# A change to a kernel

A Trainium2 kernel in raw Bass. Each change is traced through the code before it is run; then its result is given, and at the end why.

## The inputs

From the reference program:

~~~python
D_MODEL = 1024
BATCH = 1
SEQ = 512
DEPTH = 1
PLE_DIM = 256
MLA_HEADS = 4
QK_NOPE_DIM = 128
QK_ROPE_DIM = 64
QK_HEAD_DIM = QK_NOPE_DIM + QK_ROPE_DIM
V_HEAD_DIM = 128
Q_LORA_RANK = 256
KV_LORA_RANK = 128
ROPE_THETA = 10000.0
MLA_WIDTH = MLA_HEADS * V_HEAD_DIM
Q_BLOCK = 128
MLSTM_HEADS = 4
MLSTM_HEAD_DIM = 128
MLSTM_WIDTH = MLSTM_HEADS * MLSTM_HEAD_DIM
CONV_WIDTH = 4
CHUNK = 64
D_MIX = MLA_WIDTH + MLSTM_WIDTH
IN_SIZES = (Q_LORA_RANK, KV_LORA_RANK, QK_ROPE_DIM, MLSTM_WIDTH, MLSTM_WIDTH, MLSTM_WIDTH, MLSTM_WIDTH, MLSTM_HEADS, MLSTM_HEADS)
D_IN = sum(IN_SIZES)
D_FF = ((8 * D_MODEL + 3 * 256 - 1) // (3 * 256)) * 256
EPS = 1e-6
DIFF_HEADS = 4
DIFF_HEAD_DIM = 64
DIFF_WIDTH = DIFF_HEADS * 2 * DIFF_HEAD_DIM
FOX_HEADS = 8
FOX_HEAD_DIM = 64
FOX_WIDTH = FOX_HEADS * FOX_HEAD_DIM
MIX_WIDTH = DIFF_WIDTH + FOX_WIDTH
IN_COLS = 3 * DIFF_WIDTH + 3 * FOX_WIDTH + FOX_HEADS
D_FF_2 = 4 * D_MODEL
N_BUCKETS = 32
MAX_DISTANCE = 128
NEG = -1e30
def setup_inputs(seed=0):
    out = dict(first_inputs(seed))
    for name, value in second_inputs(seed + 1).items():
        if name != "x":
            out[name + "_2"] = value
    return out
def setup_inputs(seed=0):
    import zlib
    import numpy as np
    out = dict(_drawn_inputs(seed))
    spreads = {}
    factors = {'q_norm': 4.841,
     'kv_norm': 2.756,
     'conv_b': 14.835,
     'gate_bias_i': 200.0,
     'b_f_2': 48.032,
     'lam_q1_2': 200.0,
     'lam_k1_2': 4.229,
     'lam_q2_2': 120.336,
     'lam_k2_2': 21.592,
     'subln_g_2': 2.743,
     'mlstm_norm': 5.226}
    for name, (base, spread) in spreads.items():
        noise = np.random.default_rng([zlib.crc32(name.encode()), seed]).standard_normal(out[name].shape)
        drawn = base * np.exp(spread * noise) if base else spread * noise
        out[name] = __import__('jax').numpy.asarray(drawn.astype(out[name].dtype))
    for name, factor in factors.items():
        out[name] = (out[name] * factor).astype(out[name].dtype)
    return out
~~~

## The kernel

This version passes the check below. Parts that the changes do not touch are left out, as marked.

~~~python
import math
from contextlib import ExitStack
import numpy as np
import concourse.bass as bass
from concourse import mybir
F32 = mybir.dt.float32
F32R = mybir.dt.float32r
I32 = mybir.dt.int32
ALU = mybir.AluOpType
ACT = mybir.ActivationFunctionType
AXIS_X = mybir.AxisListType.X
P = 128
S = 512
ST = S // P
# ... lines 15 to 19 left out
ML_H, ML_D, ML_W, TAPS = 4, 128, 512, 4
# ... lines 21 to 29 left out
GATE_F_ROW = 32
DF_H, DF_D, FX_H, FX_D = 4, 64, 8, 64
# ... lines 32 to 45 left out
CONV = [f"m{c}{h}" for h in range(ML_H) for c in "qk"]
# ... lines 47 to 66 left out
    return slabs[m] + 1
COLS, NCOLS = {}, 0
for _name, _n in [("attn_pre_norm", 8), ("attn_post_norm", 8), ("ffn_pre_norm", 8), ("ffn_post_norm", 8),
# ... lines 70 to 76 stand in the diff
         + [("attn_post", KD, KD), ("attn_post_b", 2, 1), ("ffn_pre", KD, KD - 1), ("ffn_post", KD, KD + 1), ("pre_2", KD, KD - 1)]
         + [("df", DF_H, 0)]
         + [("post_2", KD, KD), ("post_2_b", 4, 3), ("mlp_pre_2", KD, KD - 1), ("mlp_post_2", KD, KD), ("mlp_post_2_b", 1, 0)])
NORM_NO, SQ0, ADD0, RSTD0 = {}, {}, {}, {}
_sq = _add = NRSTD = 0
for _n, (_name, _t, _a) in enumerate(NORMS):
    NORM_NO[_name], SQ0[_name], ADD0[_name] = _n, _sq, _add
# ... lines 84 to 94 left out
EARLY, LATE = slice(0, S // 2), slice(S // 2, S)
PARTS = (EARLY, LATE)
def token_tiles(name):
    return range(ST // 2, ST) if name.endswith("_b") else range(ST // 2) if name in HALVED else range(ST)
# ... lines 99 to 105 stand in the diff
          + ["ncum"] + [f"fv{t}" for t in range(ST)] + ["fq2", "fk2", "fq3", "fk3"])
SPLIT_NO = {name: n for n, name in enumerate(SPLITS)}
# ... lines 108 to 114 stand in the diff
    for a in PASSES[g]:
        if v < HEADS[a] * ST:
# ... lines 117 to 152 left out
SCORE0, EXP0, UNIT0, HEAD0 = {}, {}, {}, {}
# ... lines 154 to 163 left out
LAG_T, LAG_LO, LAG_PV = ({g: lag + (g == "fx") for g in PASSES} for lag in (3, 4, 5))
LAG_HEAD = {a: LAG_PV[g] + ST for g in PASSES for a in PASSES[g]}
LAG_TAIL = {g: LAG_PV[g] + 1 for g in PASSES}
DF_SPREAD_BANKS = (0, 1, 5, 7)
CONVERT_AHEAD = {1: 7, 2: 8, 3: 9, 5: 10, 7: 11, 9: 12}
# ... lines 169 to 179 stand in the diff
HALF = P // 2
def df_tiles(h):
    first = SET + 6 * (h % 2)
# ... lines 183 to 193 left out
    h = int(key[2])
    return (df_tiles(h) if key[0] == "d" else FX_TILES[h])["low"]
# ... lines 196 to 206 stand in the diff
def at_head(a, step, lag):
    first = 0
    for other in PASSES[a] if a in PASSES else PASSES["first"]:
        if other == a:
            break
# ... lines 212 to 220 stand in the diff
    uses, freed = {}, {}
    def use(key, bank, full, free, turns=1, step=0):
        uses[key] = (bank, freed.get(bank), full)
        freed[bank] = (free[0], free[1] + (turns - 1) * step)
    def slab(name, n=0):
        return (sem.slab_used, SLAB0[name] + n + 1)
    def split(name):
        return (sem.operand_lo, SPLIT_NO[name] + 1)
    def stat(name, used, value, bank_of=STAT_BANK):
        n = NORM_NO[name]
        use(("stat", name), bank_of, (sem.stat_ready, n + 1), (sem.root_done, n + 1))
        use(("spread", name), bank_of, (sem.spread_ready, n + 1), (used, value))
    def fill(key):
# ... lines 234 to 240 left out
        elif key in EXPANDED:
# ... lines 242 to 244 left out
        elif key == "mlstat":
            use(("stat", "ml"), STAT_BANK, (sem.stat_ready, NORM_NO["ml"] + 1), (sem.ml_mean, 1))
        elif key[:6] == "mlnorm":
            h = int(key[6])
            filled = (sem.spread_ready, NORM_NO["ml"] + 1) if h == ML_H - 1 else (sem.ml_spread, h + 1)
# ... lines 250 to 252 left out
    def attention(g):
# ... lines 254 to 256 left out
        for v in range(units_of(g)):
            a, u = unit_at(g, v)
# ... lines 259 to 276 stand in the diff
                n = HEAD0[a] + u // ST
                free = {"ml": (sem.ml_kept, u // ST + 1), "df": (sem.ctx_read, u // ST + 1),
                        "fx": (sem.ctx_summed, u // ST + 1) if u // ST < FX_H - 1 else (sem.mix_lo, FX_SPLIT[FX_H - 1] + 1)}
                use(("ctx", a, u // ST), CTX_BANKS[a][u // ST % len(CTX_BANKS[a])], (sem.ctx_ready, (UNIT0[a] + u + 1) // 2), free.get(a, (sem.mix_lo, n + 1)))
# ... lines 281 to 291 left out
    for n, name in enumerate(DENSE):
        if n == 1:
            stat("cq", sem.rank_scaled, 2)
            stat("ckv", sem.rank_scaled, 3, 4)
        taken = (sem.gate_in, n // 3 + 1) if name[1] == "o" else (sem.conv_in, CONV.index(name) + 1)
        use(name, (1, 2, 3, 5, 6, 0, 1, 2, 3, 0, 6, 5)[n], slab(name), taken)
    use("gate_cols", 4, (sem.gate_cols_ready, 1), (sem.gate_cols_done, 1))
    use("bias", STAT_BANK, (sem.bias_ready, 1), (sem.bias_row, 1))
# ... lines 300 to 312 left out
        use(("first", "glu", i), i, (sem.group_done, 1), glu_free(i))
# ... lines 314 to 332 left out
    use(("stat", "df"), STAT_BANK, (sem.stat_ready, n + 1), (sem.root_done, n + 1))
    for t in range(ST):
        use(f"fv{t}", (2, 6, 3, 4)[t], slab("fv", 3), split(f"fv{t}"))
    for h in range(DF_H):
        filled = (sem.spread_ready, n + 1) if h == DF_H - 1 else (sem.df_spread, h + 1)
        use(("spread", f"df{h}"), DF_SPREAD_BANKS[h], filled, (sem.head_normed, ML_H + h + 1))
# ... lines 339 to 353 left out
                use(("first", "up", i), (0, 1, 4, 5)[i], (sem.group_done, 2), (sem.relu_done, i + 1))
# ... lines 355 to 368 left out
class Semaphores:
    def __init__(self, new):
# ... lines 371 to 376 left out
        self.square_loaded = new("square_loaded")
        self.square_cast = new("square_cast")
# ... lines 379 to 385 left out
        self.stat_ready = new("stat_ready")
# ... lines 387 to 403 left out
        self.r_done = new("r_done")
# ... lines 405 to 408 left out
        self.operand_hi = new("operand_hi")
        self.operand_lo = new("operand_lo")
        self.out_gate = new("out_gate")
        self.gate_in = new("gate_in")
        self.score_ready = new("score_ready")
        self.negmax_done = new("negmax_done")
        self.exp_done = new("exp_done")
        self.gated = new("gated")
# ... lines 417 to 475 left out
        self.part_done = new("part_done")
        self.group_done = new("group_done")
# ... lines 478 to 488 stand in the diff
        h_sb = sb("residual", [P, KD, S], F32)
        u_at = nc.sbuf_base
        u_hi, u_lo = sb("u_hi", [P, KD, S], F32R), sb("u_lo", [P, KD, S], F32R)
        arena_at = nc.sbuf_base
        arena = sb("arena", [P, ARENA, S], F32R)
        part = nc.alloc_sbuf_tensor_at("part", [P, KD, S], F32, offset=u_at + -u_at % 32)
        early = nc.alloc_sbuf_tensor_at("early", [P, SET, S], F32, offset=arena_at + -arena_at % 32)
# ... lines 496 to 498 left out
        tiles = sb("tiles", [P, NTILES, S], F32)
# ... lines 500 to 503 left out
        square = sb("square", [P, 3, P], F32)
# ... lines 505 to 513 left out
        neg_m, exp_m = small[:, 0:ML_H * ST], small[:, ML_H * ST:2 * ML_H * ST]
# ... lines 515 to 518 left out
        ident_r, mask_r, flip_r = (square_r[:, n] for n in range(3))
        def t(n):
            return tiles[:, n]
        def ar(n):
            return arena[:, n]
        def col(name, n=0):
            return cols[:, COLS[name] + n:COLS[name] + n + 1]
        sem = Semaphores(lambda name: ctx.enter_context(nc.semaphore(name)))
        uses = plan_psum(sem)
        aside_loaded = [ctx.enter_context(nc.semaphore(f"aside_loaded{n}")) for n in range(GROUP)]
        slab_loaded = [ctx.enter_context(nc.semaphore(f"slab_loaded{n}")) for n in range(2)]
        key_twice = [ctx.enter_context(nc.semaphore(f"key_twice{h}")) for h in range(DF_H)]
# ... lines 531 to 536 stand in the diff
            eng.wait_ge(filled, at(value, it, step))
            return bank[b]
        onehot, rel_bias = tiles[64:64 + BUCKETS, PROB], tiles[64:64 + BUCKETS, PROB + 1, 0:DF_H]
        bias_rows = tiles[0:DF_H, SSUM]
        def bias_tile(part, h):
            flat = arena[:, BIAS:BIAS + 4].rearrange("p t n -> p (t n)")
# ... lines 543 to 559 left out
        def exp_slot(a, v, j):
            if a == "ml":
                return (2 * v) % 4
            if a == "df":
                return (2 * v + j) % 8
            return v % 4
        def aside(s, low):
            first = FIRST_AT + s % GROUP * 4 + 2 * low
            return arena[:, first:first + 2].rearrange("p t n -> p (t n)")
# ... lines 569 to 574 stand in the diff
            return tiles[:, SQ + n % 2]
        def fx_values(j):
            return arena[:, VH + 2 * j:VH + 2 * j + 2].rearrange("p t n -> p (t n)")
# ... lines 578 to 593 left out
        def _(sp):
# ... lines 595 to 610 left out
            def twice(h):
                sp.wait_ge(sem.operand_lo, SPLIT_NO[f"dk{h}"] + 1)
                for j in range(2):
                    own, other = head_rows(j), head_rows(1 - j)
                    for tile in (df_tiles(h)["k"][j], df_tiles(h)["low"][j]):
                        sp.dma_start(arena[other, tile].bitcast(F32), arena[own, tile].bitcast(F32)).then_inc(key_twice[h], 16)
            def fox_query(p):
                sp.wait_ge(sem.operand_hi, SPLIT_NO[f"fq{p}"] + 1)
                for j in range(2):
                    own = head_rows(j)
                    sp.dma_start(arena[own, FX_TILES[p]["one"][j]].bitcast(F32), arena[own, FX_TILES[p]["q"][j]].bitcast(F32)).then_inc(fox_query_set[p], 16)
            def fox_key(p):
                sp.wait_ge(sem.operand_hi, SPLIT_NO[f"fk{p}"] + 1)
                for j in range(2):
                    own, other = head_rows(j), head_rows(1 - j)
                    sp.dma_start(arena[other, FX_TILES[p]["k"][j]].bitcast(F32), arena[own, FX_TILES[p]["k"][j]].bitcast(F32)).then_inc(fox_key_set[p], 16)
            def fox_rows():
                sp.wait_ge(sem.operand_lo, SPLIT_NO["ncum"] + 1)
                for h in range(FX_H):
                    other = head_rows(1 - h % 2)
                    sp.dma_start(arena[other, FX_TILES[h // 2]["low"][h % 2]].bitcast(F32), forget_rows[other, :].bitcast(F32)).then_inc(fox_rows_set[h], 16)
            def load_aside(name, scores):
                sp.wait_ge(sem.score_ready, scores)
# ... lines 634 to 673 left out
        def _(pool):
            pool.dma_start(square[:], square_in).then_inc(sem.square_loaded, 16)
            pool.dma_start(onehot, onehot_in).then_inc(sem.onehot_loaded, 16)
            pool.dma_start(rel_bias, relb_in).then_inc(sem.onehot_loaded, 16)
            def sum_of_squares(name):
                for k in range(1, KD):
                    pool.wait_ge(sem.sq_done, SQ0[name] + k + 1)
                    if k > 1:
                        pool.wait_ge(sem.ssum_done, ADD0[name] + k - 1)
# ... lines 683 to 688 stand in the diff
            for h in GATE_TANH.values():
                pool.wait_ge(sem.out_tanh, h - 1)
                nc.gpsimd.tensor_scalar(t(MO + h), t(MO + h), 1.0, 0.5, ALU.add, ALU.mult).then_inc(sem.out_gate, 1)
# ... lines 692 to 699 left out
            def picked(p):
                pool.wait_ge(sem.operand_hi, SPLIT_NO[f"fq{p}"] + 1)
# ... lines 702 to 707 left out
            for name, part_ in (("mlp_post_2", EARLY), ("mlp_post_2_b", LATE)):
                for k in BY_POOL[name]:
                    pool.wait_ge(sem.y_scaled, Y0[name] + k + 1)
                    nc.gpsimd.tensor_tensor(h_sb[:, k, part_], h_sb[:, k, part_], tiles[:, k, part_], ALU.add).then_inc(sem.pool_added, 1)
            pool.wait_ge(sem.bias_loaded, 16)
        @block.tensor
        def _(pe):
            def claim(key):
                b, before, _ = uses[key]
                if before:
                    pe.wait_ge(*before)
                return bank[b]
            def three(o, ws, xs, first, last):
                pe.matmul(o, ws[0], xs[0], start=first, stop=False)
                pe.matmul(o, ws[0], xs[1], start=False, stop=False)
                return pe.matmul(o, ws[1], xs[0], start=False, stop=last)
# ... lines 724 to 733 left out
            def pair(hi, lo, rows=slice(0, P), cols_=slice(0, S)):
                return arena[rows, hi, cols_], arena[rows, lo, cols_]
# ... lines 736 to 840 left out
                    pe.wait_ge(sem.mix_lo, HEAD0["df"] + DF_H)
# ... lines 842 to 863 left out
            def attention(g, score, values, fill=projection):
                units, unit0 = units_of(g), UNIT0[PASSES[g][0]]
                for step in range(units + LAG_TAIL[g]):
                    v = step - LAG_T[g]
                    if 0 <= v < units:
# ... lines 869 to 871 left out
                        if a == "ml":
                            pe.wait_ge(sem.gated, n + 1)
# ... lines 874 to 883 left out
                    if 0 <= v < units and v % 2:
# ... lines 885 to 890 left out
                        rows = head_rows(0) if a == "fx" and h == FX_H - 1 else slice(0, P)
# ... lines 892 to 924 left out
            pe.wait_ge(sem.square_loaded, 16)
# ... lines 926 to 931 left out
            for n, name in enumerate(DENSE):
# ... lines 933 to 939 left out
                elif n == 8:
                    o = claim("gate_cols")
                    pe.wait_ge(sem.gate_scanned, 1)
                    for c in range(2):
                        for i in range(ST):
                            at_ = (c * ST + i) * ML_H
                            last = pe.transpose(o[:, at_:at_ + ML_H], tiles[0:ML_H, TMP + c, i * P:(i + 1) * P], square[0:ML_H, 0, 0:ML_H])
                    last.then_inc(sem.gate_cols_ready, 1)
                    pe.wait_ge(sem.onehot_loaded, 32)
                    pe.matmul(claim("bias")[0:DF_H, :], rel_bias, onehot, start=True, stop=True).then_inc(sem.bias_ready, 1)
# ... lines 950 to 965 stand in the diff
                for h in range(4):
                    pe.wait_ge(sem.sq_done, SQ0[name] + h + 1)
                    for i in range(ST):
                        last = summed(o, h * ST + i, squares(h)[:, i * P:(i + 1) * P], True, True)
                    last.then_inc(sem.stat_ready if h == 3 else done, 1)
# ... lines 971 to 978 left out
            def expansion(key):
                name, first = EXPANSION_SLAB[key], EXPANSION_BLOCK[key]
                slot = arrived(name)
                if key[0] == "q":
                    pe.wait_ge(sem.operand_lo, SPLIT_NO["cq1"] + 1)
                    last = features(key, slot, first, [rank(0), rank(1)])
                else:
                    pe.wait_ge(sem.operand_lo, SPLIT_NO["ckv"] + 1)
# ... lines 987 to 992 left out
            def first_fill(key, first, end):
                if key in EXPANDED:
                    expansion(key)
                elif key == "mlstat":
                    head_stats("ml", lambda h: early[:, ML_SQ[h]], sem.ml_stat)
                elif key[:6] == "mlnorm":
                    if key == "mlnorm0":
                        pe.wait_ge(sem.rstd_done, NORM_NO["ml"] + 1)
                    head_spread("ml", int(key[6]), sem.ml_spread)
                elif key[:4] == "out1":
# ... lines 1003 to 1008 left out
                    o = bank[uses[("out1", m, 0)][0]]
                    for k in range(first, end):
                        three(o[:, :], slab(0, out_slot(OUT1, m), k), pair(MIX_HI + k, MIX_LO + k), k == 4, False)
                else:
                    projection(key, first, end)
# ... lines 1014 to 1019 stand in the diff
                for keys in (A_KPE_H, A_KPE_L):
                    pe.matmul(o[:, 0:w], arena[:, A_QPE[h], i * P:w], arena[:, keys, 0:w], start=False, stop=False)
                pe.matmul(o[:, i * P:w], ident_r, mask_r, start=False, stop=True).then_inc(sem.score_ready, 1)
            def ml_values(h, j):
                return pair(VH + j, VL + j, cols_=slice(h * P, (h + 1) * P))
# ... lines 1025 to 1044 left out
            for m in range(KD - 2):
                out1(m, 0, slice(0, S)).then_inc(sem.slab_used, 1)
# ... lines 1047 to 1093 left out
            pe.wait_ge(sem.operand_lo, SPLIT_NO["p1"] + 1)
# ... lines 1095 to 1138 left out
                head_stats("df", lambda h: t(SQ + h % 2), sem.df_stat)
            def df_spreads():
                pe.wait_ge(sem.rstd_done, NORM_NO["df"] + 1)
                for h in range(DF_H):
                    head_spread("df", h, sem.df_spread)
# ... lines 1144 to 1197 left out
            for half in range(2):
# ... lines 1199 to 1219 left out
                def down(it, tiles_=range(2), half=half):
                    for i in tiles_:
                        o = None
                        for n in range(2):
                            slot = arrived(f"down_{half}", 2 * i + n, it, 4)
                            if n == 0:
                                key = ("down", half, i)
                                free = sem.half_copied if half == 0 else sem.half_added
# ... lines 1228 to 1262 left out
        def _(act):
# ... lines 1264 to 1276 left out
            def operand_hi(name, dst, src, scale=1.0):
                nc.scalar.activation(dst, src, ACT.Copy, scale=scale).then_inc(sem.operand_hi, 1)
            def stacked_hi(name, pair_, src, scale=1.0):
                for j in range(2):
                    own = head_rows(j)
                    ins = nc.scalar.activation(arena[own, pair_[j]], src[own, :], ACT.Copy, scale=scale)
# ... lines 1283 to 1324 left out
            def tokens_hi(name, dst, norm=None):
                if norm:
                    act.wait_ge(sem.rstd_done, NORM_NO[norm] + 1)
                for i in range(ST):
                    operand_hi(None, ar(dst + i), full(act, f"{name}{i}")[:, :], rstds[:, RSTD0[norm], i:i + 1] if norm else 1.0)
            def attention(g, softmax, head, filled=None, convert=None, contexts=None):
                units, unit0 = units_of(g), UNIT0[PASSES[g][0]]
                for step in range(units + LAG_TAIL[g]):
# ... lines 1333 to 1340 left out
                    if 0 <= v < units:
                        a, n = unit_at(g, v)
                        if a == "mla" and n < 4:
                            act.wait_ge(sem.gated, ML_H * ST - (n == 0))
# ... lines 1345 to 1371 left out
            def softmax_exp(a):
                def run(n, h, i, j):
# ... lines 1374 to 1377 left out
                    nc.scalar.activation(tiles[:, PROB + exp_slot(a, n, j), 0:w], o[:, 0:w], ACT.Exp, bias=negmax[:, e:e + 1],
                                         accum_out=rowsum[:, e:e + 1]).then_inc(sem.exp_done, 1)
# ... lines 1380 to 1385 left out
            pre_hi(0, lambda k: act.wait_ge(x_loaded[k], 16), SLAB0["mv"], "attn_pre", "attn_pre_norm")
# ... lines 1387 to 1390 left out
            nc.scalar.activation(lam_exp[:, :], full(act, "lambda")[:, 0:2], ACT.Exp).then_inc(sem.lambda_exp, 1)
            act.wait_ge(sem.gate_abs, 1)
            e_row, l_row = tiles[0:ML_H, PROB + 1], tiles[0:ML_H, PROB + 2]
            nc.scalar.activation(e_row, e_row, ACT.Exp, scale=-1.0).then_inc(sem.act_step, 1)
            act.wait_ge(sem.act_step, 1)
            nc.scalar.activation(l_row, e_row, ACT.Ln, bias=cols[0:ML_H, COLS["one"]:COLS["one"] + 1]).then_inc(sem.gate_log, 1)
# ... lines 1397 to 1399 left out
            nc.scalar.activation(early[:, COS], early[:, TURNS], ACT.Sin, scale=-1.0, bias=col("half_pi")).then_inc(sem.rope_tables, 1)
            def rank_square(n):
                act.wait_ge(sem.rank_copied, n + 1)
                nc.scalar.activation(early[:, RANK_SQ[n]], early[:, RANK_RAW[n]], ACT.Square).then_inc(sem.sq_done, 1)
            rank_square(0)
            slab_hi(SLAB0["ckv"])
            rank_square(1)
            act.wait_ge(sem.rope_added, 1)
            for n in range(2):
# ... lines 1409 to 1417 stand in the diff
                act.wait_ge(sem.conv_done, n + 1)
                nc.scalar.activation(acc, acc, ACT.Silu).then_inc(sem.conv_silu, 1)
                act.wait_ge(sem.conv_silu, n + 1)
                operand_hi(CONV[n], ar((KH if keys else QH) + h), acc, ML_SCALE if keys else 1.0)
# ... lines 1422 to 1425 left out
            for i, name in enumerate(DENSE):
# ... lines 1427 to 1437 left out
                if n == 6:
# ... lines 1439 to 1442 left out
                    nc.scalar.activation(bias_rows, full(act, "bias")[0:DF_H, :], ACT.Copy).then_inc(sem.bias_row, 1)
                if n >= 2:
                    act.wait_ge(sem.operand_lo, SPLIT_NO[CONV[n - 2]] + 1)
                act.wait_ge(sem.conv_in, n + 1)
                nc.scalar.activation(conv_tile(n), conv_input(n), ACT.Identity, scale=col("conv_w", (TAPS - 1) * 8 + c),
                                     bias=col("conv_b", c)).then_inc(sem.conv_start, 1)
# ... lines 1449 to 1456 left out
            nc.scalar.activation(exp_m[:, :], exp_m[:, :], ACT.Exp).then_inc(sem.least_done, 1)
            def first_filled(key):
                if key[0] == "v":
                    operand_hi(key, u_hi[:, int(key[1])], full(act, key)[:, :])
                elif key[:2] == "kn":
                    operand_hi(key, u_hi[:, 4 + int(key[2])], full(act, key)[:, :])
                elif key[:2] == "qn":
                    operand_hi(key, ar(QH + int(key[2])), full(act, key)[:, :], MLA_SCALE)
                elif key == "mlstat":
                    all_roots = roots[:, RSTD0["ml"]:RSTD0["ml"] + ML_H].rearrange("p h n -> p (h n)")
                    act.wait_ge(sem.ml_mean, 1)
# ... lines 1468 to 1478 stand in the diff
                    nc.scalar.activation(ar(MIX_HI + h), full(act, ("ctx", "mla", h))[:, :], ACT.Copy).then_inc(sem.mix_hi, 1)
# ... lines 1480 to 1485 stand in the diff
                if step in ROTARY_SPLIT:
                    n = ROTARY_SPLIT[step]
# ... lines 1488 to 1494 left out
                if 0 <= h < ML_H:
                    act.wait_ge(sem.head_normed, h + 1)
                    nc.scalar.activation(ar(MIX_HI + 4 + h), t(TMP + h % 2), ACT.Copy).then_inc(sem.ml_hi, 1)
# ... lines 1498 to 1542 left out
            def glu(it):
                for i in range(4):
# ... lines 1545 to 1552 left out
                    else:
                        act.wait_ge(sem.hidden_scaled, at(m + 1, it, 2))
                        nc.scalar.activation(arena[:, at(m, it, 2)], t(SQ + m), ACT.Copy).then_inc(sem.hidden_hi, 1)
# ... lines 1556 to 1686 left out
                    nc.scalar.activation(arena[own, MIX_HI + 4 + h // 2], full(act, ("ctx", "fx", h))[head_rows(0), :], ACT.Copy).then_inc(sem.mix_hi, 1)
# ... lines 1688 to 1779 left out
        def _(dve):
# ... lines 1781 to 1787 left out
            def stt(o, a, s, b, op0, op1, accum_out=None):
                return nc.vector.scalar_tensor_tensor(o, a, s, b, op0, op1, accum_out=accum_out)
# ... lines 1790 to 1804 left out
            def operand_lo(name, dst, src, hi, scale=1.0):
                dve.wait_ge(sem.operand_hi, SPLIT_NO[name] + 1)
                low(dst, src, hi, scale).then_inc(sem.operand_lo, 1)
            def stacked_lo(name, hi, lo, src, scale, swap):
                dve.wait_ge(sem.operand_hi, SPLIT_NO[name] + 1)
                for j in range(2):
                    own = head_rows(j)
                    ins = low(arena[head_rows(1 - j) if swap else own, lo[j]], src[own, :], arena[own, hi[j]], scale)
# ... lines 1813 to 1887 left out
            def post_norm_by_parts(name, gain, r, pre_gain, between):
                for c, part_ in enumerate(PARTS):
# ... lines 1890 to 1902 left out
                    def lower(k):
                        dve.wait_ge(sem.u_hi, U0[r] + c * KD + k + 1)
                        low(u_lo[:, k, part_], h_sb[:, k, part_], u_hi[:, k, part_], col(pre_gain, k)).then_inc(sem.u_lo, 1)
# ... lines 1906 to 1957 left out
            def row_maxima(a):
                per = PER_UNIT[a][1]
# ... lines 1960 to 1967 left out
            def softmax(a, normalise):
                per = PER_UNIT[a][1]
                def run(v):
                    e = EXP0[a] + per * v
                    dve.wait_ge(sem.exp_done, e + per)
# ... lines 1973 to 1981 left out
            nc.vector.memset(root_table[:, :], 0.0).then_inc(sem.table_zero, 1)
            def lambda_products():
# ... lines 1984 to 1994 stand in the diff
                link(nc.vector.tensor_copy(turns_, early[:, POS].bitcast(I32)))
                link(nc.vector.tensor_scalar(ang, turns_, col("inv_freq"), None, ALU.mult))
                magic = 1.5 * 2.0 ** 23
                link(nc.vector.tensor_scalar(turns_, ang, 1.0 / (2.0 * math.pi), magic, ALU.mult, ALU.add))
# ... lines 1999 to 2007 left out
                stt(turns_, ang, -1.0, ang, ALU.mult, ALU.max).then_inc(sem.angle_abs, 1)
            slab_lo(-1)
            dve.wait_ge(sem.cols_loaded, 16)
            for k in range(KD):
                pre_lo(k, 0, SLAB0["mv"], None, "attn_pre_norm")
# ... lines 2013 to 2019 stand in the diff
            slab_lo(SLAB0["rg"])
            tokens_lo("mv", VH, VL, "attn_pre")
            slab_lo(SLAB0["cq0"])
            rows = slice(0, ML_H)
            i_rows, f_rows = slice(ROPE, ROPE + ML_H), slice(ROPE + GATE_F_ROW, ROPE + GATE_F_ROW + ML_H)
            r, a, l, f = (tiles[rows, PROB + n] for n in range(4))
            m, bm, zero = tiles[rows, TMP], tiles[rows, TMP + 1], tiles[rows, SQ]
# ... lines 2027 to 2031 left out
            nc.vector.tensor_scalar(f, f, cols[rows, c + 1:c + 2], None, ALU.add).then_inc(sem.gate_rows, 1)
            nc.vector.tensor_scalar(r, r, cols[rows, c:c + 1], None, ALU.add).then_inc(sem.gate_rows, 1)
            nc.vector.memset(zero, 0.0)
            dve.wait_ge(sem.gate_rows, 2)
            stt(a, f, -1.0, f, ALU.mult, ALU.max).then_inc(sem.gate_abs, 1)
# ... lines 2037 to 2039 left out
            def rank_taken(n):
                tt(early[:, RANK_RAW[n]], full(dve, ("cq0", "cq1", "ckv")[n])[:, :], t(RSTD), ALU.mult).then_inc(sem.rank_copied, 1)
# ... lines 2042 to 2046 left out
            tt(tiles[second, TMP + 1], o[first, :], early[first, SIN], ALU.mult).then_inc(sem.rope_read, 1)
# ... lines 2048 to 2056 left out
            link(nc.vector.tensor_tensor_scan(a, zero, f, 0.0, ALU.add, ALU.add))
            tt(r, r, a, ALU.subtract).then_inc(sem.r_done, 1)
            dve.wait_ge(sem.r_done, 1)
            rank_taken(2)
            slab_lo(SLAB0[DENSE[0]])
# ... lines 2062 to 2068 stand in the diff
                operand_lo(CONV[n], ar((KL if keys else QL) + h), conv_tile(n), ar((KH if keys else QH) + h), ML_SCALE if keys else 1.0)
            def ranks_scaled():
                factor = rstd("cq")
                for n in range(2):
                    stt(early[:, RANK_RAW[n]], early[:, RANK_RAW[n]], col("q_norm", n), factor[:, :], ALU.mult, ALU.mult).then_inc(sem.rank_scaled, 1)
                factor = rstd("ckv")
                stt(early[:, RANK_RAW[2]], early[:, RANK_RAW[2]], col("kv_norm"), factor[:, :], ALU.mult, ALU.mult).then_inc(sem.rank_scaled, 1)
            def out_gate(h):
                tt(t(MO + h), full(dve, f"mo{h}")[:, :], t(RSTD), ALU.mult).then_inc(sem.gate_in, 1)
            def near_bias():
                dve.wait_ge(sem.bias_row, 1)
                nc.vector.tensor_scalar(bias_rows[:, 0:BIAS_W], bias_rows[:, 0:BIAS_W], bias_rows[:, S - 1:S], None, ALU.subtract)
                nc.vector.memset(bias_rows[:, BIAS_W:S - 1], NEG).then_inc(sem.bias_near, 1)
            for i, name in enumerate(DENSE):
# ... lines 2083 to 2101 left out
                for d in range(1, TAPS):
                    ins = stt(acc[:, d:S], o[:, 0:S - d], col("conv_w", (TAPS - 1 - d) * 8 + h), acc[:, d:S], ALU.mult, ALU.add)
                    if d < TAPS - 1:
                        link(ins)
                ins.then_inc(sem.conv_done, 1)
# ... lines 2107 to 2116 left out
            def qpe_taken(key):
                n, swapped = divmod(int(key[3]), 2)
                if not swapped:
                    dve.wait_ge(sem.operand_lo, SPLIT_NO["qpe0" if n else "kpe1"] + 1)
                tt(t(TMP + swapped), full(dve, key)[:, :], early[:, SIN if swapped else COS], ALU.mult).then_inc(sem.rope_read, 1)
                if swapped:
                    dve.wait_ge(sem.rope_read, 3 + 2 * n)
                    tt(t(TMP), t(TMP), t(TMP + 1), ALU.add).then_inc(sem.rope_added, 1)
            def first_taken(key):
                if key[:3] == "qpe":
                    qpe_taken(key)
                elif key == "mlstat":
                    every = rstds[:, RSTD0["ml"]:RSTD0["ml"] + ML_H].rearrange("p h n -> p (h n)")
                    stt(every, full(dve, ("stat", "ml"))[:, 0:ML_H * ST], 1.0 / ML_D, guard, ALU.mult, ALU.add).then_inc(sem.ml_mean, 1)
# ... lines 2131 to 2133 left out
            def first_split(key):
                if key[0] == "v":
                    operand_lo(key, u_lo[:, int(key[1])], bank[uses[key][0]][:, :], u_hi[:, int(key[1])])
                elif key[:2] == "kn":
                    operand_lo(key, u_lo[:, 4 + int(key[2])], bank[uses[key][0]][:, :], u_hi[:, 4 + int(key[2])])
                elif key[:2] == "qn":
                    split_bank(key, QH + int(key[2]), QL + int(key[2]), MLA_SCALE)
            def ml_gate(v):
# ... lines 2142 to 2153 stand in the diff
                low(arena[r, MIX_LO + tile], src, arena[r, MIX_HI + tile]).then_inc(sem.mix_lo, 1)
            def ml_normed(h):
# ... lines 2156 to 2159 left out
                tt(t(TMP + h % 2), early[:, ML_KEPT[h]], factor[:, :], ALU.mult).then_inc(sem.head_normed, 1)
# ... lines 2161 to 2165 left out
            def ml_guard():
                dve.wait_ge(sem.least_done, 1)
                dve.wait_ge(sem.gated, ML_H * ST)
                dve.wait_ge(sem.exp_done, EXP0["ml"] + ML_H * ST)
# ... lines 2170 to 2175 left out
            def first_contexts(step):
                h = at_head("ml", step, LAG_HEAD["ml"])
                if h is not None:
                    dve.wait_ge(sem.sq_done, SQ0["ml"] + h + 1)
                    dve.wait_ge(sem.out_gate, h + 1)
                    o = bank[uses["ctx", "ml", h][0]]
                    stt(early[:, ML_KEPT[h]], o[:, :], col("mlstm_norm", h), t(MO + h), ALU.mult, ALU.mult).then_inc(sem.ml_kept, 1)
                mla_head(step)
            def first_head(step):
# ... lines 2185 to 2191 left out
                if 0 <= h < ML_H:
                    dve.wait_ge(sem.ml_hi, h + 1)
                    low(ar(MIX_LO + 4 + h), t(TMP + h % 2), ar(MIX_HI + 4 + h)).then_inc(sem.ml_lo, 1)
# ... lines 2195 to 2229 left out
            def hidden(m, tile, lo, first, it):
                dve.wait_ge(sem.hidden_hi, at(first + tile + 1, it, 2))
                low(arena[:, at(lo + tile, it, 2)], t(SQ + m), arena[:, at(tile, it, 2)]).then_inc(sem.hidden_lo, 1)
# ... lines 2233 to 2338 left out
                p0, p1 = (tiles[:, PROB + exp_slot("df", v, j), 0:w] for j in range(2))
# ... lines 2340 to 2349 left out
            rows = slice(0, FX_H)
# ... lines 2351 to 2360 left out
            dve.wait_ge(sem.ctx_ready, UNIT0["fx"] // 2)
            a, l, f, zero = tiles[rows, PROB + 1], tiles[rows, PROB + 2], tiles[rows, PROB + 3], forget_rows[rows, :].bitcast(F32)
# ... lines 2363 to 2365 left out
            nc.vector.tensor_copy(forget_rows[:, :], col("zero").to_broadcast([P, S]))
# ... lines 2367 to 2386 left out
                    dve.wait_ge(sem.mix_lo, HEAD0["df"] + h + 1)
# ... lines 2388 to 2549 left out
    o, first = each_tile(i["w_out"], 0, D), by_group(np.concatenate(gate_up[:GROUP], axis=1))
# ... lines 2551 to 2568 left out
    first = by_group(i["w_up_2"])
# ... lines 2570 to 2572 left out
        first = GROUP * P if half == 0 else FF2 // 2
# ... lines 2574 to 2580 left out
def columns(i):
# ... lines 2582 to 2595 left out
    c[:, COLS["eps_down"]] = EPS * DOWN * DOWN
    c[:, COLS["one"]] = 1.0
    n = np.arange(P) % (ROPE // 2)
    c[:, COLS["inv_freq"]] = np.float32(10000.0) ** (-(2 * n).astype(np.float32) / np.float32(ROPE))
    c[:, COLS["sign"]] = np.where(np.arange(P) % ROPE < ROPE // 2, -1.0, 1.0)
# ... lines 2601 to 2608 stand in the diff
    d = np.maximum(dist, 1).astype(np.float32)
    large = exact + (np.log(d / np.float32(exact)) / np.float32(math.log(MAX_DISTANCE / exact)) * np.float32(BUCKETS - exact))
    return np.where(dist < exact, dist, np.minimum(large.astype(np.int32), BUCKETS - 1))
def kernel(**inputs):
# ... lines 2613 to 2622 left out
    square = np.zeros((P, 3, P), np.float32)
# ... lines 2624 to 2636 left out
~~~

## The check

Each version is built for the chip and then run in the instruction-level simulator with its race detector on. The run must end, and the outputs must be finite and agree with the reference within bounds. A version can fail by a data race, a semaphore race, a deadlock, NaN or inf, wrong values, a read of memory that it has not written, or a refusal by the build. The simulator fills memory that was never written with NaN and refuses most reads of bytes that still belong to an earlier tile.

## Change 1, to the kernel above

~~~diff
--- before.py
+++ after.py
@@ -70,7 +70,7 @@
                   ("ln_attn_pre_2", 8), ("ln_attn_post_2", 8), ("ln_mlp_pre_2", 8), ("ln_mlp_post_2", 8),
                   ("q_norm", 2), ("kv_norm", 1), ("mlstm_norm", 4), ("subln", 1), ("conv_w", 32), ("conv_b", 8),
                   ("gate_bias", 2), ("b_f_2", 1), ("lam", 4), ("eps", 1), ("eps_down", 1), ("one", 1),
-                  ("inv_freq", 1), ("sign", 1), ("half_pi", 1), ("zero", 1), ("pick", 8), ("pick_ml", 4)]:
+                  ("inv_freq", 1), ("sign", 1), ("half_pi", 1), ("zero", 1), ("pick", 8)]:
     COLS[_name] = NCOLS
     NCOLS += _n
 NORMS = ([("attn_pre", KD, KD - 1), ("cq", 2, 0), ("ckv", 1, 0), ("ml", ML_H, 0)]
@@ -99,7 +99,7 @@
 Y0 = {"attn_post": 0, "attn_post_b": KD, "ffn_post": 2 * KD, "post_2": 3 * KD, "post_2_b": 4 * KD, "mlp_post_2": 5 * KD, "mlp_post_2_b": 6 * KD}
 H0 = {"attn_post": 0, "attn_post_b": KD, "ffn_post": 2 * KD, "ple": 3 * KD, "post_2": 4 * KD, "post_2_b": 5 * KD, "mlp_post_2": 6 * KD}
 U0 = [0, KD, 3 * KD, 4 * KD, 5 * KD]
-SPLITS = ([f"mv{t}" for t in range(ST)] + ["kpe0", "kpe1", "r"] + CONV[0:2] + ["cq0", "cq1", "ckv"] + CONV[2:]
+SPLITS = ([f"mv{t}" for t in range(ST)] + ["kpe0", "kpe1"] + CONV[0:2] + ["cq0", "cq1", "ckv"] + CONV[2:]
           + ["qpe0"] + [f"v{t}" for t in range(ST)] + ["kn0", "qn0", "kn1", "qn1", "qpe1", "kn2", "kn3", "qn2", "qn3"] + ["p0", "p1"]
           + ["dq0", "dk0"] + [f"bias{h}" for h in range(4)] + [f"dv{t}" for t in range(ST)]
           + ["dq1", "dk1", "dq2", "dk2", "dq3", "dk3", "fq0", "fk0", "fq1", "fk1"]
@@ -108,7 +108,7 @@
 ATTN = ["ml", "mla", "df", "fx"]
 PASSES = {"first": ("ml", "mla"), "df": ("df",), "fx": ("fx",)}
 HEADS = {"ml": ML_H, "mla": MLA_H, "df": DF_H, "fx": FX_H}
-PER_UNIT = {"ml": (2, 1), "mla": (1, 1), "df": (2, 2), "fx": (1, 1)}
+PER_UNIT = {"ml": (1, 1), "mla": (1, 1), "df": (2, 2), "fx": (1, 1)}
 def units_of(g):
     return sum(HEADS[a] * ST for a in PASSES[g])
 def unit_at(g, v):
@@ -169,11 +169,12 @@
 CONVERT_BEFORE = {1: 7, 2: 8, 4: 9, 6: 10, 8: 11, 10: 12}
 PAIR_START, PAIR_COLS = (0, 3 * P), 11 * P
 MIX_HI, MIX_LO, SET = 0, 8, 16
-QH, QL, KH, KL, VH, VL, ROWS, SEL, BIAS = (SET + n for n in (0, 4, 8, 12, 16, 20, 24, 26, 12))
+QH, QL, KH, KL, VH, VL, BIAS = (SET + n for n in (0, 4, 8, 12, 16, 20, 12))
 A_QPE, A_KPE_H, A_KPE_L = (SET + 25, SET + 29, SET + 8, SET + 12), SET + 27, SET + 28
 RANK, RANK_LOW = (0, 1, 2), (8, 9, 10)
 RANK_RAW, RANK_SQ = (4, 5, 6), (12, 13, 14)
 ML_KEPT, ML_SQ = (4, 5, 6, 7), (12, 13, 14, 11)
+DECAYS, DECAYS_MASKED = (6, 14, SET + 24, SET + 26), (4, 13, 5, 3)
 POS, TURNS = 15, 7
 SIN, COS = POS, TURNS
 ARENA = SET + 30
@@ -196,11 +197,7 @@
 PROB, MO, TMP, SSUM, SQ, RSTD, NTILES = 0, 4, 8, 10, 11, 13, 14
 SECOND_FILL_BANK, SECOND_FILLS = 6, ("qpe3", "kn3", "qn3", "mlnorm0", "mlnorm2", "fk2", "fk3", "oa1", "oa3", "oa5", "oa7")
 PT_BANKS, STAT_BANK = {"ml": (3, 4), "mla": (3, 4), "df": (3, 4), "fx": (2, 3, 4)}, 7
-SCORE_BANKS = {"ml": (0, 1, 2, 6), "mla": (0, 1, 2), "df": (0, 1, 2, 6), "fx": (0, 1)}
-ML_SCORES = {}
-for _u in range(ML_H * ST):
-    for _j in range(1 if _u % ST < ST // 2 else 2):
-        ML_SCORES[_u, _j] = SCORE_BANKS["ml"][len(ML_SCORES) % len(SCORE_BANKS["ml"])]
+SCORE_BANKS = {"ml": (0, 1, 2), "mla": (0, 1, 2), "df": (0, 1, 2, 6), "fx": (0, 1)}
 CTX_BANKS = {"ml": (5,), "mla": (5,), "df": (5,), "fx": (5,)}
 def at(n, it, per):
     return it * per + n
@@ -212,9 +209,6 @@
         first += HEADS[other]
     h = (step - lag) // ST - first
     return h if step >= lag and (step - lag) % ST == 0 and 0 <= h < HEADS[a] else None
-def ml_products(i):
-    first = S // 2 if i < ST // 2 else 0
-    return slice(first, first + (i + 1) * P)
 def first_turn(it):
     return isinstance(it, int) and it == 0
 def plan_psum(sem):
@@ -259,18 +253,8 @@
             per, _ = PER_UNIT[a]
             for j in range(per):
                 n = SCORE0[a] + per * u + j
-                if a == "ml" and j == 1:
-                    free = (sem.gated, u + 1)
-                else:
-                    free = (sem.exp_done, EXP0[a] + PER_UNIT[a][1] * u + j + 1)
-                if a != "ml":
-                    use(("score", a, u, j), SCORE_BANKS[a][(per * u + j) % len(SCORE_BANKS[a])], (sem.score_ready, n + 1), free)
-                elif (u, 1) in ML_SCORES:
-                    use(("score", a, u, j), ML_SCORES[u, j], (sem.score_ready, n + 1), free)
-                elif j == 0:
-                    use(("score", a, u, 0), ML_SCORES[u, 0], (sem.score_ready, n + 1), (sem.gated, u + 1))
-                else:
-                    uses["score", a, u, 1] = (ML_SCORES[u, 0], None, (sem.score_ready, n + 1))
+                free = (sem.gated, u + 1) if a == "ml" else (sem.exp_done, EXP0[a] + PER_UNIT[a][1] * u + j + 1)
+                use(("score", a, u, j), SCORE_BANKS[a][(per * u + j) % len(SCORE_BANKS[a])], (sem.score_ready, n + 1), free)
             n = UNIT0[a] + u
             use(("pT", a, u), PT_BANKS[a][n % len(PT_BANKS[a])], (sem.pT_ready, n + 1), (sem.pT_lo, n + 1))
             if u % ST == ST - 1:
@@ -478,11 +462,13 @@
         self.df_spread = new("df_spread")
         self.df_stat = new("df_stat")
         self.ctx_read = new("ctx_read")
-        self.sel_set = new("sel_set")
+        self.decay_stored = new("decay_stored")
+        self.decay_masked = new("decay_masked")
         self.bias_near = new("bias_near")
         self.fox_query = new("fox_query")
 def build(nc, xT, pT_in, pos_in, cols_in, square_in, onehot_in, relb_in, stream, out):
     scratch = nc.dram_tensor("bias_rows", [DF_H, S], F32, kind="Internal").ap()
+    decay_rows = nc.dram_tensor("decay_rows", [ML_H, S], F32, kind="Internal").ap()
     with ExitStack() as ctx:
         def sb(name, shape, dt):
             return ctx.enter_context(nc.sbuf_tensor(name, shape, dt))
@@ -531,6 +517,7 @@
         fox_query_set = [ctx.enter_context(nc.semaphore(f"fox_query_set{p}")) for p in range(FX_H // 2)]
         fox_key_set = [ctx.enter_context(nc.semaphore(f"fox_key_set{p}")) for p in range(FX_H // 2)]
         fox_rows_set = [ctx.enter_context(nc.semaphore(f"fox_rows_set{h}")) for h in range(FX_H)]
+        decay_loaded = [ctx.enter_context(nc.semaphore(f"decay_loaded{h}")) for h in range(ML_H)]
         x_loaded = [ctx.enter_context(nc.semaphore(f"x_loaded{k}")) for k in range(KD)]
         def full(eng, key, it=0, step=0):
             b, _, (filled, value) = uses[key]
@@ -569,6 +556,9 @@
         def aside_whole(s):
             first = s % GROUP * 4 + 2
             return aside_raw[:, first:first + 2].rearrange("p t n -> p (t n)")
+        def decays(h):
+            n = DECAYS[h]
+            return early[:, n] if n < SET else arena[:, n].bitcast(F32)
         def conv_tile(n):
             return early[:, (3, 11)[n % 2]]
         def conv_input(n):
@@ -683,6 +673,20 @@
                     nc.gpsimd.tensor_tensor(t(SSUM), t(SSUM), t(SQ + k % 2), ALU.add).then_inc(sem.ssum_done, 1)
             sum_of_squares("attn_pre")
             pool.dma_start(early[:, POS].bitcast(I32), pos_in.partition_broadcast(P)).then_inc(sem.pos_loaded, 16)
+            pool.wait_ge(sem.r_done, 1)
+            pool.dma_start(decay_rows, tiles[0:ML_H, PROB]).then_inc(sem.decay_stored, 16)
+            pool.wait_ge(sem.decay_stored, 16)
+            pool.wait_ge(sem.operand_lo, SPLIT_NO["ckv"] + 1)
+            pool.wait_ge(sem.stat_ready, NORM_NO["ckv"] + 1)
+            for h in range(ML_H):
+                pool.dma_start(decays(h), decay_rows[h].partition_broadcast(P)).then_inc(decay_loaded[h], 16)
+            pool.wait_ge(sem.square_loaded, 16)
+            for h in range(ML_H):
+                pool.wait_ge(decay_loaded[h], 16)
+                if h == ML_H - 1:
+                    pool.wait_ge(sem.operand_lo, SPLIT_NO[CONV[6]] + 1)
+                nc.gpsimd.tensor_tensor(early[:, DECAYS_MASKED[h]].rearrange("p (i k) -> p i k", k=P), decays(h).rearrange("p (i k) -> p i k", k=P),
+                                        square[:, 1:2].to_broadcast([P, ST, P]), ALU.add).then_inc(sem.decay_masked, 1)
             pool.wait_ge(sem.bias_near, 1)
             pool.dma_start(scratch, bias_rows).then_inc(sem.bias_stored, 16)
             pool.wait_ge(sem.bias_stored, 16)
@@ -950,16 +954,9 @@
             def ml_score(n, h, i):
                 w = (i + 1) * P
                 o = claim(("score", "ml", n, 0))
-                if n == 0:
-                    pe.wait_ge(sem.square_cast, 1)
                 if i == 0:
-                    pe.wait_ge(sem.operand_lo, SPLIT_NO["r"] + 1)
-                if n == 0:
-                    pe.wait_ge(sem.sel_set, 1)
-                pe.matmul(o[:, 0:w], arena[:, SEL, h * P:(h + 1) * P], arena[:, ROWS, 0:w], start=True, stop=False)
-                pe.matmul(o[:, i * P:w], ident_r, mask_r, start=False, stop=True).then_inc(sem.score_ready, 1)
-                o = claim(("score", "ml", n, 1))[:, ml_products(i)]
-                three(o, pair(QH + h, QL + h, cols_=slice(i * P, w)), pair(KH + h, KL + h, cols_=slice(0, w)),
+                    pe.wait_ge(sem.operand_lo, SPLIT_NO[CONV[2 * h + 1]] + 1)
+                three(o[:, 0:w], pair(QH + h, QL + h, cols_=slice(i * P, w)), pair(KH + h, KL + h, cols_=slice(0, w)),
                       True, True).then_inc(sem.score_ready, 1)
             def head_stats(name, squares, done):
                 o = claim(("stat", name))
@@ -1014,6 +1011,8 @@
             def mla_score(n, h, i):
                 w = (i + 1) * P
                 o = claim(("score", "mla", n, 0))
+                if n == 0:
+                    pe.wait_ge(sem.square_cast, 1)
                 if i == 0:
                     pe.wait_ge(sem.operand_lo, SPLIT_NO[f"qn{h}"] + 1)
                 three(o[:, 0:w], pair(QH + h, QL + h, cols_=slice(i * P, w)), (u_hi[:, 4 + h, 0:w], u_lo[:, 4 + h, 0:w]), True, False)
@@ -1409,9 +1408,6 @@
                 operand_hi(f"kpe{n}", arena[n * ROPE:(n + 1) * ROPE, A_KPE_H], tiles[0:ROPE, TMP])
             slab_hi(SLAB0[DENSE[0]])
             rank_square(2)
-            act.wait_ge(sem.r_done, 1)
-            act.wait_ge(sem.sel_set, 1)
-            operand_hi("r", arena[0:ML_H, ROWS], tiles[0:ML_H, PROB])
             def convolved(n):
                 h, keys = n // 2, n % 2
                 acc = conv_tile(n)
@@ -1468,11 +1464,14 @@
                     nc.scalar.activation(all_roots, all_roots, ACT.Sqrt).then_inc(sem.root_done, 1)
             def ml_exp(n, h, i, j):
                 w = (i + 1) * P
-                o = full(act, ("score", "ml", n, 1 if i < ST // 2 else 0))
+                if i == 0:
+                    act.wait_ge(sem.decay_masked, h + 1)
                 if n >= 2:
                     act.wait_ge(sem.gated, n - 1)
-                nc.scalar.activation(tiles[:, PROB + exp_slot("ml", n, 0), 0:w], o[:, 0:w], ACT.Exp,
-                                     bias=neg_m[:, i * ML_H + h:i * ML_H + h + 1]).then_inc(sem.exp_done, 1)
+                bias, e = neg_m[:, i * ML_H + h:i * ML_H + h + 1], PROB + exp_slot("ml", n, 0)
+                if i:
+                    nc.scalar.activation(tiles[:, e, 0:w - P], decays(h)[:, 0:w - P], ACT.Exp, bias=bias)
+                nc.scalar.activation(tiles[:, e, w - P:w], early[:, DECAYS_MASKED[h], w - P:w], ACT.Exp, bias=bias).then_inc(sem.exp_done, 1)
             def mla_head(step):
                 h = at_head("mla", step, LAG_HEAD["mla"])
                 if h is not None:
@@ -1480,6 +1479,8 @@
             def first_contexts(step):
                 h = at_head("ml", step, LAG_HEAD["ml"])
                 if h is not None:
+                    if h:
+                        act.wait_ge(sem.exp_done, EXP0["ml"] + 2 * ST)
                     nc.scalar.activation(early[:, ML_SQ[h]], full(act, ("ctx", "ml", h))[:, :], ACT.Square).then_inc(sem.sq_done, 1)
                 mla_head(step)
             def first_head(step):
@@ -1984,11 +1985,6 @@
                 dve.wait_ge(sem.cols_loaded, 16)
                 c = COLS["lam"]
                 tt(lam_prod[0:DF_D, :], cols[0:DF_D, c:c + 2], cols[0:DF_D, c + 2:c + 4], ALU.mult).then_inc(sem.lambda_product, 1)
-            def set_selectors():
-                nc.vector.tensor_copy(ar(ROWS), col("zero").to_broadcast([P, S]))
-                for h in range(ML_H):
-                    ins = nc.vector.tensor_copy(arena[:, SEL, h * P:(h + 1) * P], col("pick_ml", h).to_broadcast([P, P]))
-                ins.then_inc(sem.sel_set, 1)
             def rotary_angles():
                 dve.wait_ge(sem.pos_loaded, 16)
                 ang, turns_ = early[:, POS], early[:, TURNS]
@@ -2013,7 +2009,6 @@
             lambda_products()
             dve.wait_ge(sem.square_loaded, 16)
             nc.vector.tensor_copy(square_r[:, :, :], square[:, :, :]).then_inc(sem.square_cast, 1)
-            set_selectors()
             nc.vector.tensor_scalar(sub_gain[:, :], col("subln"), 1.0 - LAMBDA_INIT, None, ALU.mult)
             rotary_angles()
             inverse_root("attn_pre")
@@ -2062,7 +2057,6 @@
             dve.wait_ge(sem.operand_lo, SPLIT_NO["kpe1"] + 1)
             link(nc.vector.tensor_tensor_scan(m, r, r, 0.0, ALU.max, ALU.max))
             tt(bm, m, a, ALU.add).then_inc(sem.gate_scanned, 1)
-            operand_lo("r", arena[GATE_F_ROW:GATE_F_ROW + ML_H, ROWS], r, arena[rows, ROWS])
             def convolved(n):
                 h, keys = n // 2, n % 2
                 dve.wait_ge(sem.conv_silu, n + 1)
@@ -2142,12 +2136,12 @@
                 h, i = v // ST, v % ST
                 w = (i + 1) * P
                 e = EXP0["ml"] + v
-                o = full(dve, ("score", "ml", v, 1))
+                o = full(dve, ("score", "ml", v, 0))
                 dve.wait_ge(sem.exp_done, e + 1)
                 if v >= 2:
                     dve.wait_ge(sem.pT_ready, UNIT0["ml"] + v - 1)
                 p = tiles[:, PROB + prob_slot("ml", v), 0:w]
-                stt(p, o[:, ml_products(i)], 1.0, tiles[:, PROB + exp_slot("ml", v, 0), 0:w], ALU.mult, ALU.mult,
+                stt(p, o[:, 0:w], 1.0, tiles[:, PROB + exp_slot("ml", v, 0), 0:w], ALU.mult, ALU.mult,
                     accum_out=rowsum[:, e:e + 1]).then_inc(sem.gated, 1)
             def mix_low(n, r, tile, src):
                 dve.wait_ge(sem.mix_hi, n + 1)
@@ -2601,8 +2595,6 @@
     c[:, COLS["half_pi"]] = math.pi / 2
     for h in range(FX_H):
         c[h::GATE_F_ROW, COLS["pick"] + h] = 1.0
-    for h in range(ML_H):
-        c[h, COLS["pick_ml"] + h] = c[GATE_F_ROW + h, COLS["pick_ml"] + h] = 1.0
     return c
 def bucket_of(dist):
     exact = BUCKETS // 2
~~~

### Trace

**Step 1, hunks in order.**
- COLS: `pick_ml` (4 last columns) goes. SPLITS: `"r"` goes, so later numbers drop by one.
- PER_UNIT["ml"] becomes (1, 1), changing SCORE0.
- ROWS and SEL go. DECAYS = (6, 14, 40, 42), DECAYS_MASKED = (4, 13, 5, 3).
- ml score banks become (0, 1, 2). ML_SCORES and `ml_products` go. Each ml score is freed by `gated`.
- Semaphores: `sel_set` out; `decay_stored`, `decay_masked`, four `decay_loaded` in. DRAM `decay_rows` [4, 512] and helper `decays(h)` are added.
- Pool: store, four broadcast loads, four masked adds.
- PE: ml_score is the q·k product only; the `square_cast` wait moves to mla n == 0.
- ACT: split of r removed; ml_exp reads SBUF in one or two pieces; first_contexts gains a wait.
- DVE: set_selectors and the low part of r go; ml_gate reads score 0. Host: pick_ml fill goes.

**Step 2, source of the decays.** DVE runs `tt(r, r, a, ALU.subtract).then_inc(sem.r_done, 1)` on tiles[0:4, PROB]. Pool waits r_done ≥ 1, stores [4, 512], then waits decay_stored ≥ 16 before reading DRAM. A DMA that reads what an earlier DMA of the same queue writes is not ordered by the queue; the Trainium skill's DMA page asks for exactly that completion wait. Can tile PROB be overwritten during the store? The first exp writes `PROB + exp_slot("ml", 0, 0)` = tile 0, but only after decay_masked ≥ 1, which follows decay_stored. The printed DVE code after r_done only reads r (`tensor_tensor_scan(m, r, r, ...)`). Closed by the `act.wait_ge(sem.decay_masked, h + 1)` line.

The onehot rows 64:96 of tile 0 are read by the PE bias matmul. ACT reads `full(act, "bias")` before any exp, so that read has finished.

**Step 3, destinations of the loads.** Head 0 lands in early 6 = RANK_RAW[2], head 1 in early 14 = RANK_SQ[2]. RANK_RAW[2] is last read for the ckv split; Pool waits operand_lo for ckv, and the low half itself follows the high half. RANK_SQ[2] is read by the ckv statistic; Pool waits stat_ready for NORM_NO["ckv"] + 1. Heads 2 and 3 land in arena 40 and 42, the former ROWS and SEL. A_QPE is 41, 45, 24, 28, A_KPE is 43 and 44, and VL ends at 39, so no overlap. Dtypes: F32 on both sides (`bitcast(F32)` for the arena tiles), no cast. Each load has its own semaphore, so no count is shared.

**Step 4, masked copies.** h=0 writes early 4 = RANK_RAW[0], h=1 early 13 = RANK_SQ[1], h=2 early 5 = RANK_RAW[1], h=3 early 3 = the even conv tile. cq0 and cq1 precede ckv in SPLITS, and the cq statistic precedes the ckv one, so the same two waits cover 4, 5 and 13. Is tile 3 still live? Even convs are 0, 2, 4, 6, the last being 6; Pool waits operand_lo for CONV[6] at h == 3. n=7 uses tile 11. `conv_input` returns `tiles[:, SQ + n % 2]`, so it lives in `tiles`, not in an early tile.

Operands: all SBUF, F32, shape [128, 4, 128], the mask being [128, 1, 128] broadcast; square is loaded, wait printed. GpSimd touches no PSUM here.

**Step 5, values.** Before, the score was r_h[k] plus mask[q, k] on the diagonal block. Now for i=0, w=128: masked columns 0:128 only. For i=2, w=384: raw 0:256, masked 256:384. For i=3: raw 0:384, masked 384:512. The mask was added in each 128-column block, partition as q, column as k, matching ident times mask. Bias is the same neg_m column. The gate multiplies `o[:, 0:w]` with the same range, and PE writes `o[:, 0:w]`. Masked lanes give product times 0 with finite products. Equal to before.

**Step 6, completion of the two-piece exp.** The first activation has no increment; the second carries exp_done. ACT is strict FIFO per the Trainium skill's TensorE page, and passing code already increments only on the last of a run (stacked_hi, near_bias). Slots: unit v uses tile (2v)%4; `gated ≥ v - 1` covers unit v-2. Holds for v=2 (gated ≥ 1) and v=15 (gated ≥ 14).

**Step 7, reuse by contexts.** Head h's context is at step 9 + 4h.
- h=0 (step 9): kept in early 4 = MASKED[0], square in 12. Units 0..3 are long gated, and the context needs them.
- h=1 (step 13): square in 13 = MASKED[1], units 4..7; the wait exp_done ≥ 8 covers it. Kept goes to early 5 = MASKED[2], read by units 8..11. Could unit 11 still be reading? DVE waits sq_done for head 1, issued by ACT at step 13. PE transposes unit 11 at step 14 after `gated`, so its exp belongs to an earlier or the same step; the exact lag is left out. If the exp of unit 11 comes before that square on ACT, ACT FIFO order plus sq_done orders it.
- h=2 (step 17): square in 14 = DECAYS[1], units 4..7, covered by 8. Kept in 6 = DECAYS[0], done.
- h=3: square in 11, kept in 7; no decay there. MASKED[3] = 3 meets mla's MIX_HI 3 much later.

MIX_HI 4..7 wait for head_normed, which needs the statistic of all four heads.

**Step 8, PSUM and counts.** Unit u claims bank u % 3, freed by gated u-2; gate u-3 needs score and exp u-3 and, through `pT_ready`, the transposes up to unit u-5, no PE work after the claim of unit u. Bank 6 leaves the ml pass, and `freed` hands its later fills the previous DENSE user. PER_UNIT shifts score_ready totals by 16; printed users go through SCORE0. The arguments of load_aside are left out.

**Step 9, removed waits.** PE no longer waits for the r split; it waits operand_lo of CONV[2h+1], which also covers q. The square_cast wait: ml transposes before mla follow `gated`, a DVE increment later than the cast in DVE order. sel_set guarded only removed tiles.

**Step 10, deadlock.** Pool now blocks on CONV[6] before bias_near and the out_gate work. CONV[6] needs ACT, DVE and PE in the dense loop; printed waits there name no Pool product but `onehot_loaded`, whose DMAs Pool issues at its start. ACT's first exp comes after that loop, and the ckv waits come earlier. No cycle is visible.

**Step 11, forecast.** No fault was found in the printed lines. The riskiest access is DVE writing early 5 for head 1 while units 8..11 use it as MASKED[2]; the sq_done wait behind ACT's ordered exps closes it, subject to the unprinted step lag. A pass is expected, with a small residual risk of a data race there.

Verdict before the run: it passes the check (chance of passing: 82 in 100).

### Result

The version deadlocked.

~~~text
DeadlockException: Deadlock detected!
simulate(): machine quiescent with 7 timeline(s) still parked — deadlock:
  Core 0: DVE waits for PE, PE waits for DVE.
  The program has branches, so an instruction said to be still to come may never run.
  Core 0: DVE is stuck at I-8464 (TensorReduce, kernel.py:1966): score_ready (Sem142) is 16 and must be >= 17. PE I-1231 (Matmult, kernel.py:1021) would add 1, but comes 6 instructions after I-1225, where PE is stuck; 79 more instructions would add to it.
  Core 0: PE is stuck at I-1225 (EventSemaphore, just before kernel.py:725): gated (Sem145) is 15 and must be >= 16. DVE I-8471 (TensorScalarPtr, kernel.py:1790) would add 1, but comes 4 instructions after I-8464, where DVE is stuck.
  Core 0: PL is stuck at I-346 (DMACopy, kernel.py:698): hidden_scaled (Sem170) is 0 and must be >= 22. DVE I-8856 (TensorTensor, kernel.py:1788) would add 1, but comes 210 instructions after I-8464, where DVE is stuck; 25 more instructions would add to it.
  Core 0: SP is stuck at I-10590 (FusedRegOps, just before kernel.py:586): slab_lo (Sem101) is 23 and must be >= 24. DVE I-8545 (TensorTensor, kernel.py:1788) would add 1, but comes 43 instructions after I-8464, where DVE is stuck; 114 more instructions would add to it.
  Core 0: ACT is stuck at I-6510 (Activation, kernel.py:1484): ctx_ready (Sem150) is 5 and must be >= 6. PE I-1244 (Matmult, kernel.py:919) would add 1, but comes 18 instructions after I-1225, where PE is stuck; 34 more instructions would add to it.
~~~

## Trying a fix

DVE, in a TensorReduce likely belonging to `row_maxima`, needs `score_ready` >= 17, the first mla score. PE stops before that matmul in `claim`, needing `gated` >= 16, which DVE adds seven instructions after the TensorReduce. The change gave ml the banks (0, 1, 2) with one score per unit, freed by (`gated`, u + 1). Thus ml unit 15 holds bank 15 % 3 = 0, and mla unit 0 claims bank 0 next: the rotation has a reuse distance of one at the seam instead of three. The waits of ACT, Pool and SP follow from this. A repair must leave ml units 13, 14 and 15 in banks 0, 1 and 2. Rotating ml to (2, 0, 1) does that; rotating mla instead would also move the banks that later passes inherit.

~~~diff
--- before.py
+++ after.py
@@ -198,5 +198,5 @@
 SECOND_FILL_BANK, SECOND_FILLS = 6, ("qpe3", "kn3", "qn3", "mlnorm0", "mlnorm2", "fk2", "fk3", "oa1", "oa3", "oa5", "oa7")
 PT_BANKS, STAT_BANK = {"ml": (3, 4), "mla": (3, 4), "df": (3, 4), "fx": (2, 3, 4)}, 7
-SCORE_BANKS = {"ml": (0, 1, 2), "mla": (0, 1, 2), "df": (0, 1, 2, 6), "fx": (0, 1)}
+SCORE_BANKS = {"ml": (2, 0, 1), "mla": (0, 1, 2), "df": (0, 1, 2, 6), "fx": (0, 1)}
 CTX_BANKS = {"ml": (5,), "mla": (5,), "df": (5,), "fx": (5,)}
 def at(n, it, per):
~~~

The first three mla scores now wait for `gated` 14, 15 and 16. The message shows 15 already reached before the blocked reduction, and the sixteenth gate follows that reduction, so neither engine needs the other's later work. The first ml scores take banks 2, 0 and 1, whose printed DENSE users 7, 9 and 6 are freed before the pass. Mla and later bank assignments stay unchanged. The main risk is a fault after this point that the deadlock hid, such as reuse of a decay tile. Chance of passing: 87 in 100.

The patched version passed the check.

The pass confirms that the rotation order closed the cycle and that no second fault lay behind it in the simulator; the patched version was not run on a chip. It cures the fault, drops no wait and gives up no part of the change. "seven instructions after the TensorReduce" should be 4, as the message says. "A repair must leave" is too strong: `(2, 1, 0)` also keeps ml unit 15 off mla unit 0's bank 0.

## Why change 1 failed

The deciding rule comes from the code and the message: a claim must not wait for an increment that stands behind the claimed score's own consumer. Before the change, `ML_SCORES` made unit 14's first score (j = 0) the last ml user of bank 0, freed by its exp. A chip would likely hang too (not run): the Trainium skill's page on debugging hangs names an unsatisfiable set of semaphore waits as a cause.

The trace in hindsight. Step 8 went wrong. It wrote "Unit u claims bank u % 3, freed by gated u-2", which is right for ml units from 3 on, and never carried the rotation into mla, where the index restarts at u = 0. Step 10 then looked for cycles chiefly around Pool and concluded "No cycle is visible".

The old `ML_SCORES` made 24 entries over four banks, so unit 14 ended on banks 0 and 1, and unit 15 on 2 and 6. A printed hint was `act.wait_ge(sem.gated, ML_H * ST - (n == 0))`: ACT asks only for 15 gates at mla unit 0, which suggests that the sixteenth may come later than work on that unit.

The early 5 reuse, raised in step 7 and ranked riskiest in step 11, also stands in the patched version, which changes only the bank order and passed.

To carry over. When a change alters the number or order of banks in one phase of a shared PSUM rotation, or the increment that frees a bank, compute the last users of that phase and the first users of the next. Then check that each claim waits for nothing that its consumer engine issues after reading the claimed result.
